# A change to a kernel

A Trainium2 kernel in raw Bass. Each change is traced through the code before it is run; then its result is given, and at the end why.

## The inputs

From the reference program:

~~~python
D_MODEL = 1024
BATCH = 1
SEQ = 512
DEPTH = 2
N_HEADS = 16
N_KV_GROUPS = 2
HEADS_PER_GROUP = N_HEADS // N_KV_GROUPS
HEAD_DIM = 64
N_KV_PARTS = 6
N_BRANCH = 3
L_CMP = 32
STRIDE_CMP = 16
L_SLC = 64
N_SEL = 16
WINDOW = 512
Q_CHUNK = 64
CONV_WIDTH = 31
FFN_HIDDEN = -(-(8 * D_MODEL) // (3 * 256)) * 256
EPS = 1e-6
NEG = -1e30
FORCE = 1e9
CHUNK = 64
N_MEM = 256
A_GROUPS = 4
A_GROUP_DIM = 128
A_WIDTH = A_GROUPS * A_GROUP_DIM
A_BLOCK = 128
FOX_HEADS = 8
FOX_HEAD_DIM = 64
FOX_WIDTH = FOX_HEADS * FOX_HEAD_DIM
Q_BLOCK = 128
POOL_WINDOWS = (2, 4, 8, 16)
POOL_GROUP_DIM = 128
POOL_WIDTH = len(POOL_WINDOWS) * POOL_GROUP_DIM
CONV_WIDTH_2 = 512
CONV_K = 3
MIX_WIDTH = 1024
EVEN_IN = 2 * A_WIDTH + 3 * FOX_WIDTH + FOX_HEADS
ODD_IN = POOL_WIDTH + 3 * CONV_WIDTH_2
XA_HEADS = 4
XA_HEAD_DIM = 128
XA_WIDTH = XA_HEADS * XA_HEAD_DIM
D_FF = -(-(8 * D_MODEL) // (3 * 256)) * 256
N_EVEN = (DEPTH + 1) // 2
N_ODD = DEPTH // 2
_drawn_inputs = setup_inputs
def setup_inputs(seed=0):
    out = dict(first_inputs(seed))
    for name, value in second_inputs(seed + 1).items():
        if name != "x":
            out[name + "_2"] = value
    return out
def setup_inputs(seed=0):
    import zlib
    import numpy as np
    out = dict(_drawn_inputs(seed))
    spreads = {}
    factors = {'a_ln_b': 2.719,
     'cmp_pos_k': 8.0,
     'b_norm': 3.994,
     'g_xa_2': 8.0,
     'g_mem_2': 5.565,
     'xa_gq_2': 8.0,
     'xa_gk_2': 8.0,
     'e_g_qn_2': 6.368,
     'e_g_kn_2': 5.733,
     'o_s_pool_2': 3.029}
    for name, (base, spread) in spreads.items():
        noise = np.random.default_rng([zlib.crc32(name.encode()), seed]).standard_normal(out[name].shape)
        drawn = base * np.exp(spread * noise) if base else spread * noise
        out[name] = __import__('jax').numpy.asarray(drawn.astype(out[name].dtype))
    for name, factor in factors.items():
        out[name] = (out[name] * factor).astype(out[name].dtype)
    return out
~~~

## The kernel

This version passes the check below. Parts that the changes do not touch are left out, as marked.

~~~python
from contextlib import ExitStack
import numpy as np
import concourse.bass as bass
from concourse import mybir
F32 = mybir.dt.float32
FR = mybir.dt.float32r
ALU = mybir.AluOpType
ACT = mybir.ActivationFunctionType
AXX = mybir.AxisListType.X
P = 128
S = 512
NT = S // P
# ... lines 13 to 17 left out
HEADS = 16
# ... lines 19 to 34 left out
COLUMNS = [
# ... lines 36 to 38 left out
    ("e_gq", 1), ("e_gk", 1), ("s_pool", 4), ("conv_w", 12), ("slopes", HEADS), ("seen", 1), ("halves", 2),
# ... lines 40 to 50 left out
        self.sem, self.total = sem, 0
# ... lines 52 to 211 left out
class Prepare(Stage):
# ... lines 213 to 216 left out
        self.squared, self.summed = c.flag("squared"), c.flag("summed")
# ... lines 218 to 220 left out
    def gpsimd(self, pool):
        c = self.c
        if self.norm:
            pool.wait_ge(self.norm.stat.sem, self.norm.stat0 + 1)
# ... lines 225 to 262 left out
class Norm(Stage):
    def __init__(self, c, source, now=False):
        self.c, self.source, self.now, self.step = c, source, now, 0
        c.last_norm = self
        self.stat, self.root, self.done = c.flag("stat"), c.flag("root_s"), c.flag("rstd_s")
        self.spread = c.flag("rstd_spread")
        self.stat0, self.root0, self.done0 = self.stat.reserve(1), self.root.reserve(1), self.done.reserve(2)
# ... lines 270 to 275 left out
    def sums(self, pe):
# ... lines 277 to 283 left out
        mm.then_inc(self.stat.sem, 1)
# ... lines 285 to 296 left out
    def scalar(self, act):
        c = self.c
        act.wait_ge(self.stat.sem, self.stat0 + 1)
# ... lines 300 to 308 left out
class DoubleNorm(Norm):
    BANK = 7
    def __init__(self, c, source):
        self.c, self.source, self.now, self.step = c, source, False, 0
        c.last_norm = self
        self.stat, self.root, self.done = c.flag("stat"), c.flag("root_s"), c.flag("rstd_s")
        self.spread = c.flag("rstd_spread")
        self.stat0, self.root0, self.first = self.stat.reserve(1), self.root.reserve(2), self.done.reserve(6)
        self.done0 = self.first + 4
        self.spread0 = self.spread.reserve(1)
        self.scaled = c.flag("x_scaled")
        self.one, self.two = c.small[:, 240:240 + NT], c.small[:, 244:244 + NT]
    def sums(self, pe):
# ... lines 322 to 331 left out
        mm.then_inc(self.stat.sem, 1)
# ... lines 333 to 341 left out
    def scalar(self, act):
        c = self.c
        act.wait_ge(self.stat.sem, self.stat0 + 1)
# ... lines 345 to 348 left out
    def vector(self, dve):
# ... lines 350 to 362 left out
        for m in range(KD):
            c.nc.vector.scalar_tensor_tensor(c.x[:, m, :], c.x[:, m, :], c.col("final_norm", m),
                                             c.psum[:, self.BANK, :], ALU.mult, ALU.mult).then_inc(self.scaled.sem, 1)
# ... lines 366 to 462 left out
class Residual(Stage):
# ... lines 464 to 476 left out
        self.squared, self.summed = c.flag("squared"), c.flag("summed")
# ... lines 478 to 528 left out
    def gpsimd(self, pool):
# ... lines 530 to 532 left out
        pool.wait_ge(self.norm.stat.sem, self.norm.stat0 + 1)
# ... lines 534 to 911 left out
class HeadSums(Stage):
    def __init__(self, c, name, tiles, heads, width, wait, buffers):
# ... lines 914 to 918 left out
        self.squares, self.stat = c.flag("hn_square"), c.flag("hn_stat")
        self.root, self.done = c.flag("hn_root"), c.flag("hn_inverse")
        self.s0, self.t0 = self.squares.reserve(n), self.stat.reserve(n)
# ... lines 922 to 925 left out
    def tensor(self, pe):
        c = self.c
        after(pe, self.root, self.r0)
        for t in range(len(self.tiles)):
# ... lines 930 to 933 left out
            mm.then_inc(self.stat.sem, 1)
# ... lines 935 to 938 left out
    def scalar(self, act):
        c = self.c
        act.wait_ge(self.stat.sem, self.t0 + len(self.tiles))
# ... lines 942 to 1182 left out
class Gates(Stage):
    N = 3 * HEADS
# ... lines 1185 to 1226 left out
class CompressedAttention(Stage):
    def __init__(self, c, q, kv, comp, gates, project):
        self.c, self.q, self.kv, self.comp, self.gates, self.project = c, q, kv, comp, gates, project
        self.bias = c.arena("cmp_bias", 38, [P, NT, HEADS, 32])
# ... lines 1231 to 1234 left out
        self.scored, self.exped, self.probs = c.flag("cs_scored"), c.flag("cs_exp"), c.flag("cs_prob")
# ... lines 1236 to 1262 left out
    def scalar(self, act):
        act.preload_act_table(ACT.Exp)
        for g in range(2):
            act.wait_ge(self.scored.sem, g + 1)
# ... lines 1267 to 1284 left out
    def score(self, dve, g):
# ... lines 1286 to 1292 left out
        dve.tensor_tensor(self.rows(g), self.rows(g), self.wide(0, g), ALU.subtract).then_inc(self.scored.sem, 1)
# ... lines 1294 to 1318 left out
    def vector(self, dve):
        for h, own, _ in self.rows():
            dve.wait_ge(self.high_done.sem, h + 1)
            dve.tensor_tensor(self.low[own], self.q[own], self.twice[h][own].bitcast(F32), ALU.subtract).then_inc(
                self.low_done.sem, 1)
    def gpsimd(self, pool):
        for h, own, other in self.rows():
            pool.wait_ge(self.high_done.sem, h + 1)
            pool.dma_start(self.twice[h][other], self.twice[h][own]).then_inc(self.copied.sem, 16)
class StackKeys(Stage):
    def __init__(self, c, kv, gates):
        self.c, self.kv, self.gates = c, kv, gates
        self.even = c.arena("keys_even", 60, [P, 4, S], FR)
        self.odd = c.arena("keys_odd", 0, [P, 4, S], FR)
        self.high, self.done = c.flag("k_high"), c.flag("k_stacked")
    def scalar(self, act):
        act.wait_ge(self.kv.key_copies.sem, 64)
        act.wait_ge(self.gates.turned.sem, 1)
        for k in range(4):
            act.activation(self.odd[:, k, :], self.kv.keys[:, k, :], ACT.Copy).then_inc(self.high.sem, 1)
    def evens(self, act):
        for k in range(4):
            act.wait_ge(self.done.sem, 2 * k + 1)
            act.activation(self.even[0:64, k, :], self.kv.keys[0:64, k, :], ACT.Copy).then_inc(self.high.sem, 1)
    def vector(self, dve):
        for k in range(4):
            keys = self.kv.keys[:, k, :]
            dve.wait_ge(self.high.sem, k + 1)
            dve.tensor_tensor(self.odd[0:64, k, :], keys[0:64], self.odd[0:64, k, :].bitcast(F32),
                              ALU.subtract).then_inc(self.done.sem, 1)
            dve.tensor_tensor(self.even[64:128, k, :], keys[64:128], self.odd[64:128, k, :].bitcast(F32),
                              ALU.subtract).then_inc(self.done.sem, 1)
class EvenKeys(Stage):
    def __init__(self, keys):
        self.keys = keys
    def scalar(self, act):
        self.keys.evens(act)
class BranchAttention(Stage):
    ROUNDS, SETS, TURNED, RING, BIASES = 4 * KD, 4, 2, 8, 3
    ORDER, LAID = (3, 2, 0, 1), (0, 1, 3, 2)
    TURN_LAG, OUT_LAG = 2, 3
    def __init__(self, c, stacked, keys, kv, comp, cmp_att, gates, distance, dist):
        self.c, self.stacked, self.keys, self.kv, self.comp = c, stacked, keys, kv, comp
        self.cmp, self.gates, self.distance, self.dist = cmp_att, gates, distance, dist
        wide = [c.place("probs_a", [P, 1024], offset=c.square_at), c.place("probs_b", [P, 1024], offset=c.up_at),
                c.arena("probs_c", 48, [P, 1024]), c.arena("probs_d", 52, [P, 1024])]
        second = [c.arena(f"probs_second{k}", 8 + k, [P, 256]) for k in range(self.SETS)]
        self.p = [(w[:, 896:1024], s[:], w[:, 512:896], w[:, 0:512]) for w, s in zip(wide, second)]
        turned = [c.arena(f"probs_turned{k}", 38 + 5 * k, [P, 1280]) for k in range(self.TURNED)]
        self.pt = [(t[:, 0:512], t[:, 512:896], t[:, 896:1152], t[:, 1152:1280]) for t in turned]
        self.biases = (c.pre[:, 0, :], c.pre[:, 1, :], c.ssq[:])
        self.parts = (c.arena("o_high", 72, [P, KD, S], FR), stacked.low)
        r = self.ROUNDS
        names = (("at_staged", HEADS), ("at_scores", 3 * r), ("at_scored", 4 * r), ("at_probs", 4 * r),
                 ("at_coef", 2 * r), ("at_fox", 4 * r), ("at_turned", 3 * r), ("at_copied", 3 * r), ("at_added", r),
                 ("at_out", r), ("o_high", KD), ("o_ready", KD))
        (self.biased, self.scores, self.scored, self.probs, self.coef, self.scaled, self.turned, self.copied,
         self.first, self.out, self.high, self.ready) = [c.flag(n) for n, _ in names]
        assert all(c.flag(n).reserve(count) == 0 for n, count in names)
        self.ready0 = 0
    def head(self, n):
        return 2 * (n // 4) + n % 2
    def branch(self, n):
        return n % 4 // 2
    def scored_at(self, n, i):
        return 4 * n + self.ORDER.index(i) + 1
    def score_bank(self, i):
        c = self.c
        return (c.psum[:, 1, 384:512], c.psum[:, 2, 0:256], c.psum[:, 1, 0:384], c.psum[:, 0, :])[i]
    def turn_bank(self, t):
        c = self.c
        return (c.psum[:, 3, :], c.psum[:, 4, 0:384], c.psum[:, 5, 0:256], c.psum[:, 4, 384:512])[t]
    def stat(self, k, n):
        at = 32 * k + 4 * (n % self.RING)
        return self.c.small[:, at:at + 4]
    def gpsimd(self, pool):
        c = self.c
        pool.wait_ge(self.dist.done.sem, self.dist.value())
        for k in range(self.BIASES):
            self.slope(pool, k)
# ... lines 1399 to 1408 stand in the diff
            pool.wait_ge(self.scored.sem, 4 * last + 4)
        pool.tensor_scalar(self.biases[head % self.BIASES], self.distance[:], self.c.col("slopes", head), None,
                           ALU.mult).then_inc(self.biased.sem, 1)
    def tensor(self, pe):
        pe.wait_ge(self.stacked.copied.sem, 32)
        pe.wait_ge(self.stacked.low_done.sem, 2)
        pe.wait_ge(self.keys.high.sem, 8)
        pe.wait_ge(self.keys.done.sem, 8)
        pe.wait_ge(self.kv.copied.sem, 2)
        pe.wait_ge(self.cmp.added.sem, 2)
        for s in range(self.ROUNDS + self.OUT_LAG):
            if s < self.ROUNDS:
                self.score(pe, s)
            if s < 2:
                self.cmp.turn(pe, s)
            if 0 <= s - self.TURN_LAG < self.ROUNDS:
                self.turn(pe, s - self.TURN_LAG)
            if 0 <= s - self.OUT_LAG:
                self.weigh(pe, s - self.OUT_LAG)
    def score(self, pe, n):
        c, h, b, pair = self.c, n % 2, self.branch(n), n // 4
        g, own = pair // 4, slice(64 * h, 64 * h + 64)
        keys = (self.keys.even, self.keys.odd)[h][:, 2 * b + g, :]
        for i in self.ORDER:
            out, t, width = self.score_bank(i), slice(i * P, (i + 1) * P), (i + 1) * P
            if n >= 1 and i != 0:
                pe.wait_ge(self.scored.sem, self.scored_at(n - 1, {3: 3, 2: 0, 1: 1}[i]))
            pe.matmul(out, self.stacked.twice[h][:, pair, t], keys[:, 0:width], start=True, stop=False,
                      skip_group_check=True)
            mm = pe.matmul(out, self.stacked.low[own, pair, t], keys[own, 0:width], start=False, stop=True,
                           skip_group_check=True)
            if i != 2:
                mm.then_inc(self.scores.sem, 1)
    def turn(self, pe, n):
        c = self.c
        if n == 0:
            pe.wait_ge(self.cmp.copied.sem, 4)
        pe.wait_ge(self.scaled.sem, 4 * n + 4)
        for t in self.LAID:
            out = self.turn_bank(t)
            if t == 0:
                after(pe, self.first, n)
            elif t != 3:
                after(pe, self.copied, 3 * (n - 1) + self.LAID.index(t) + (t == 1))
            for i in range(t, NT):
                mm = pe.transpose(out[:, (i - t) * P:(i - t + 1) * P], self.p[n % self.SETS][i][:, t * P:(t + 1) * P],
                                  c.sq["ident"][:])
            if t != 1:
                mm.then_inc(self.turned.sem, 1)
    def weigh(self, pe, n):
        c, h, b, pair = self.c, n % 2, self.branch(n), n // 4
        g, own = pair // 4, slice(64 * h, 64 * h + 64)
        acc = c.psum[:, 6 + pair % 2, :]
        if n % 4 == 0:
            after(pe, self.ready, pair - 1)
            at = slice(P * (pair % 2), P * (pair % 2) + P)
            pe.matmul(acc, self.comp.vc[:, g, at], self.cmp.pt[:, pair // 2, :], start=True, stop=False,
                      skip_group_check=True)
        for t in self.LAID:
            if t == 0:
                pe.wait_ge(self.first.sem, n + 1)
            else:
                pe.wait_ge(self.copied.sem, 3 * n + self.LAID.index(t))
            mm = pe.matmul(acc[own, t * P:S], self.kv.values[:, b, t, 64 * g:64 * g + 64], self.pt[n % self.TURNED][t],
                           start=False, stop=(n % 4 >= 2 and t == self.LAID[-1]), skip_group_check=True)
        mm.then_inc(self.out.sem, 1)
    def scalar(self, act):
        act.preload_act_table(ACT.Exp)
        for s in range(self.ROUNDS + self.TURN_LAG):
            if s < self.ROUNDS:
                for i in self.ORDER:
                    p = self.p[s % self.SETS][i]
                    act.wait_ge(self.scored.sem, self.scored_at(s, i))
                    act.activation(p, p, ACT.Exp, bias=self.stat(0, s)[:, i:i + 1], scale=-1.0,
                                   accum_out=self.stat(1, s)[:, i:i + 1]).then_inc(self.probs.sem, 1)
            n = s - self.TURN_LAG
            if n >= 0:
                for t in self.LAID[1:]:
                    act.wait_ge(self.turned.sem, 3 * n + {1: 2, 3: 2, 2: 3}[t])
                    after(act, self.out, n - self.TURNED + 1)
                    act.activation(self.pt[n % self.TURNED][t], self.turn_bank(t), ACT.Copy).then_inc(
                        self.copied.sem, 1)
            n = s - self.OUT_LAG
            if n >= 0 and n % 4 == 3:
                self.keep_high(act, n // 4)
        self.keep_high(act, KD - 1)
    def keep_high(self, act, pair):
        act.wait_ge(self.out.sem, 4 * pair + 4)
        act.activation(self.parts[0][:, pair, :], self.c.psum[:, 6 + pair % 2, :], ACT.Copy).then_inc(self.high.sem, 1)
    def vector(self, dve):
        c = self.c
        dve.wait_ge(self.cmp.probs.sem, 2)
        for s in range(self.ROUNDS + self.OUT_LAG):
            if s < self.ROUNDS:
                self.bias_and_max(dve, s)
            if 0 <= s - 1 < self.ROUNDS:
                n = s - 1
                dve.wait_ge(self.probs.sem, 4 * n + 4)
                dve.reciprocal(self.stat(2, n), self.stat(1, n)).then_inc(self.coef.sem, 1)
                dve.wait_ge(self.coef.sem, 2 * n + 1)
# ... lines 1509 to 1514 stand in the diff
                after(dve, self.out, n - self.TURNED + 1)
                dve.tensor_copy(self.pt[n % self.TURNED][0], self.turn_bank(0)).then_inc(self.first.sem, 1)
            n = s - self.OUT_LAG
            if n >= 0 and n % 4 == 3:
                pair = n // 4
                dve.wait_ge(self.high.sem, pair + 1)
                dve.tensor_tensor(self.parts[1][:, pair, :], c.psum[:, 6 + pair % 2, :],
                                  self.parts[0][:, pair, :].bitcast(F32), ALU.subtract).then_inc(self.ready.sem, 1)
    def bias_and_max(self, dve, n):
        head = self.head(n)
        for i in self.ORDER:
            width = (i + 1) * P
            if n % 4 < 2:
                dve.wait_ge(self.biased.sem, head + 1)
            after(dve, self.turned, 3 * (n - self.SETS) + 3)
            dve.wait_ge(self.scores.sem, 3 * n + {3: 1, 2: 2, 0: 2, 1: 3}[i])
            dve.tensor_copy(self.stat(4, n)[:, i:i + 1], self.c.eps[:])
            dve.tensor_tensor_reduce(self.p[n % self.SETS][i], self.score_bank(i),
                                     self.biases[head % self.BIASES][:, S - width:S], -1.0, BIG, ALU.add, ALU.min,
                                     self.stat(0, n)[:, i:i + 1]).then_inc(self.scored.sem, 1)
class CausalAttention(Stage):
    RING, PROBS = 4, 8
    SCORE_BANKS, TURN_BANKS = (4, 5, 6, 3), (7, 0)
    LAG = 4
    def __init__(self, c, name, kind, q, tiles_, where, **more):
        self.c, self.kind, self.q, self.tiles, self.more = c, kind, q, tiles_, more
        self.branches = 2 if kind == "sparse" else 1
        self.units = [(h, b, i) for h in range(2) for b in range(self.branches) for i in range(NT)]
        self.U = len(self.units)
        a = where
        self.scores_sb = [c.arena(f"{name}_sc{k}", a[0] + 2 * k, [P, S]) for k in range(self.RING)]
        self.probs_sb = [c.arena(f"{name}_pr{k}", a[1] + 2 * k, [P, S]) for k in range(self.PROBS)]
        self.pt_sb = [c.arena(f"{name}_pt{k}", kib, [P, S]) for k, kib in enumerate(a[2])]
        self.qs = c.up
        self.ks = c.pre[:, 0, :]
        if kind == "sparse":
            self.q_high = c.place("staged_high", [P, 2, S], FR, offset=c.up_at)
            self.q_low = c.place("staged_low", [P, 2, S], FR, offset=c.square_at)
        self.bias = c.pre
        names = ("at_staged", "at_scores", "at_scored", "at_probs", "at_turned", "at_copied", "at_out", "at_added",
                 "at_coef", "at_fox")
        (self.staged, self.scores, self.scored, self.probs, self.turned, self.copied, self.out, self.added,
         self.coef, self.foxed) = [c.flag(n) for n in names]
        n = tiles_ * self.U
        self.b0 = {s: s.reserve(n) for s in (self.scores, self.scored, self.probs, self.turned, self.copied,
                                             self.out, self.added)}
        self.per_stage = 6 if kind == "sparse" else 3
        self.first_stage = 3 if kind == "sparse" else 2
        self.staged0 = self.staged.reserve(self.per_stage * tiles_)
        self.coef0 = self.coef.reserve(2 * n if kind == "sparse" else n)
        self.fox0 = self.foxed.reserve(n) if kind == "fox" else 0
    def v(self, signal, it, u):
        return self.b0[signal] + u + 1 + self.U * it
    def turns(self, eng, body):
        steps, per = range(self.U), self.tiles // 2 if self.kind == "sparse" else self.tiles
        for g in range(self.tiles // per):
            body(g * per, (g, max(g - 1, 0)), steps, g == 0)
            with eng.Fori(g * per + 1, (g + 1) * per) as it:
                body(it, (g, g), steps, False)
        body(self.tiles - 1, (g, g), range(self.U, self.U + self.LAG + 3), False)
    def small(self, k, u):
        return self.c.small[:, 16 * k + u % self.U:16 * k + u % self.U + 1]
    def tensor(self, pe):
        c, U, ring = self.c, self.U, self.RING
        sparse = self.kind == "sparse"
        self.more["wait_tensor"](pe)
        def body(it, groups, steps, first):
            for s in steps:
                u = s - self.LAG
                if u < U and (u >= 0 or not first):
                    i = self.units[u % U][2]
                    bank = self.TURN_BANKS[u % 2]
                    pe.wait_ge(self.probs.sem, self.v(self.probs, it, u))
                    if u >= 2 or not first:
                        pe.wait_ge(self.copied.sem, self.v(self.copied, it, u - 2))
                    for t in range(i + 1):
                        mm = pe.transpose(c.psum[:, bank, t * P:(t + 1) * P],
                                          self.probs_sb[u % self.PROBS][:, t * P:(t + 1) * P], c.sq["ident"][:])
                    mm.then_inc(self.turned.sem, 1)
                u = s - self.LAG - 2
# ... lines 1595 to 1606 left out
                if s < U:
# ... lines 1608 to 1610 left out
                    if s >= ring or not first:
                        pe.wait_ge(self.scored.sem, self.v(self.scored, it, s - ring))
# ... lines 1613 to 1625 left out
    def stage(self, act, it, first, h):
        c, U = self.c, self.U
        if self.kind == "sparse":
            if not first:
                act.wait_ge(self.scored.sem, self.v(self.scored, it, (h + 1) * U // 2 - 1 - U))
# ... lines 1631 to 1645 left out
    def scalar(self, act):
# ... lines 1647 to 1649 left out
        def body(it, groups, steps, first):
            for s in steps:
# ... lines 1652 to 1663 left out
                if s < U:
                    width = (self.units[s][2] + 1) * P
                    act.wait_ge(self.scored.sem, self.v(self.scored, it, s))
# ... lines 1667 to 1672 left out
    def vector(self, dve):
        c, U, ring = self.c, self.U, self.RING
        self.more["wait_vector"](dve)
        def body(it, groups, steps, first):
            for s in steps:
# ... lines 1678 to 1682 left out
                if inside:
                    if s >= U:
                        dve.wait_ge(self.probs.sem, self.v(self.probs, it, u))
                    dve.reciprocal(self.small(2, u), self.small(1, u)).then_inc(self.coef.sem, 1)
# ... lines 1687 to 1691 left out
    def score(self, dve, it, s, first):
# ... lines 1693 to 1703 left out
        if self.kind == "sparse":
            dve.tensor_copy(self.small(4, s), c.eps[:])
            dve.tensor_tensor_reduce(out, scores, self.bias[:, h, S - width:S], -1.0, BIG, ALU.add,
                                     ALU.min, self.small(0, s)).then_inc(self.scored.sem, 1)
        else:
# ... lines 1709 to 1715 left out
            dve.tensor_reduce(self.small(0, s), out, AXX, ALU.min).then_inc(self.scored.sem, 1)
    def gate(self, dve, it, u):
        h, b, i = self.units[u % self.U]
        at = it * 2 + ((b + 1) * HEADS + h - (2 if u < 0 else 0))
        dve.wait_ge(self.coef.sem, self.coef0 + 2 * u + 1 + 2 * self.U * it)
        dve.tensor_tensor(self.small(3, u), self.small(2, u), self.more["gates"][:, i, bass.ds(at, 1)],
                          ALU.mult).then_inc(self.coef.sem, 1)
    def add(self, dve, it, u, g):
# ... lines 1724 to 1729 left out
        if self.kind == "sparse":
            dve.wait_ge(self.coef.sem, self.coef0 + 2 * u + 2 + 2 * U * it)
            dve.scalar_tensor_tensor(o, acc, self.small(3, u), o, ALU.mult, ALU.add).then_inc(self.added.sem, 1)
        else:
            dve.wait_ge(self.coef.sem, self.coef0 + u + 1 + U * it)
# ... lines 1735 to 1751 left out
        self.squared, self.summed, self.root, self.normed = [c.flag(n) for n in names]
# ... lines 1753 to 1777 left out
class SpatialGate(Stage):
# ... lines 1779 to 1784 left out
    def gpsimd(self, pool):
        pool.wait_ge(self.us.norm.stat.sem, self.us.norm.stat0 + 1)
# ... lines 1787 to 1829 left out
        (self.zed, self.absed, self.exped, self.lned, self.lf, self.summed, self.kept) = [c.flag(n) for n in names]
# ... lines 1831 to 1998 left out
class Memory(Stage):
    def __init__(self, c, layer, wait, mixer):
# ... lines 2001 to 2008 left out
        (self.loaded, self.squared, self.summed, self.stat, self.root, self.normed, self.high,
         self.ready) = [c.flag(x) for x in names]
        self.s = [s.reserve(k) for s, k in ((self.loaded, 16), (self.squared, KD), (self.summed, KD + 1),
                                            (self.stat, 1), (self.root, 1), (self.normed, KD + 1), (self.high, KD),
# ... lines 2013 to 2025 left out
    def tensor(self, pe):
# ... lines 2027 to 2029 left out
        pe.matmul(c.psum[:, 6, 0:MEM], c.sq["mean"][:], self.sum[:], start=True, stop=True).then_inc(self.stat.sem, 1)
    def scalar(self, act):
        c = self.c
        act.wait_ge(self.stat.sem, self.s[3] + 1)
# ... lines 2034 to 2372 left out
def constants():
# ... lines 2374 to 2377 left out
    slopes = 2.0 ** (-8.0 * (np.arange(HEADS) + 1) / HEADS)
# ... lines 2379 to 2391 left out
    return f, np.broadcast_to(slopes.astype(np.float32)[None, :], (P, HEADS)), (p >= LCMP - 1).astype(np.float32)
# ... lines 2393 to 2455 left out
~~~

## The check

Each version is built for the chip and then run in the instruction-level simulator with its race detector on. The run must end, and the outputs must be finite and agree with the reference within bounds. A version can fail by a data race, a semaphore race, a deadlock, NaN or inf, wrong values, a read of memory that it has not written, or a refusal by the build. The simulator fills memory that was never written with NaN and refuses most reads of bytes that still belong to an earlier tile.

## Change 1, to the kernel above

~~~diff
--- before.py
+++ after.py
@@ -1399,10 +1399,8 @@
         for n in range(self.ROUNDS):
             if n >= 2 and self.head(n) != self.head(n - 1) and n % 4 >= 2 and self.head(n) + self.BIASES < HEADS:
                 self.slope(pool, self.head(n) + self.BIASES)
-            for i in self.ORDER:
-                p = self.p[n % self.SETS][i]
-                pool.wait_ge(self.coef.sem, 2 * n + 2)
-                pool.tensor_scalar(p, p, self.stat(3, n)[:, i:i + 1], None, ALU.mult).then_inc(self.scaled.sem, 1)
+        pool.wait_ge(self.biased.sem, HEADS)
+        pool.wait_ge(self.scored.sem, 4 * self.ROUNDS)
     def slope(self, pool, head):
         if head >= self.BIASES:
             last = 4 * ((head - self.BIASES) // 2) + 2 + (head - self.BIASES) % 2
@@ -1509,6 +1507,10 @@
                 column = (self.branch(n) + 1) * HEADS + self.head(n)
                 dve.tensor_tensor(self.stat(3, n), self.stat(2, n), self.gates.gates[:, :, column], ALU.mult).then_inc(
                     self.coef.sem, 1)
+                dve.wait_ge(self.coef.sem, 2 * n + 2)
+                for i in self.ORDER:
+                    p = self.p[n % self.SETS][i]
+                    dve.tensor_scalar(p, p, self.stat(3, n)[:, i:i + 1], None, ALU.mult).then_inc(self.scaled.sem, 1)
             n = s - self.TURN_LAG
             if 0 <= n < self.ROUNDS:
                 dve.wait_ge(self.turned.sem, 3 * n + 1)
~~~

### Trace

1. Hunk by hunk.
 - `gpsimd`: the four `pool.tensor_scalar(p, p, self.stat(3, n)...)` per round and their `coef` wait go. After the loop come waits on `biased` for HEADS and on `scored` for 4*ROUNDS. Touched: probability buffers `self.p`, `stat(3, n)`, semaphores `coef`, `scaled`, `biased`, `scored`.
 - `vector`: after the `stat(3, n)` product, DVE waits for `coef` 2n+2 and does the four multiplications in `ORDER`, each incrementing `scaled`. Same buffers and indices.

2. Pool's remaining loop. `head(n) = 2*(n//4) + n%2`, and ROUNDS = 4*KD. The `slopes` column has 16 entries, and the heads cover 0..15 when KD is 8 (D_MODEL 1024 over 128), so ROUNDS = 32. `slope` runs for k = 0, 1, 2, then at n = 2 (head 0, slope 3), n = 3 (slope 4), n = 6 (slope 5), up to n = 26 (head 12, slope 15). At n = 27 head 13+3 = 16 is refused. That makes 3+13 = 16 increments of `biased`, whose base is asserted 0. The new wait for 16 is reachable.

3. Without the per-round pacing, can Pool overwrite a bias slot early? Slope 3 has `last` = 4*0+2+0 = 2 and waits for `scored` 12, the end of round 2, the last reader of head 0. Slope 4 has last = 3 and waits for 16. Slope 15: head-3 = 12, last = 26, wait 108; head 12 is used at rounds 24 and 26. The wait `pool.wait_ge(self.scored.sem, 4 * last + 4)` protects each slot by itself, so the removed `coef` wait was not needed for it. Readers enter through `dve.wait_ge(self.biased.sem, head + 1)` in the first two rounds of each four; the later two follow on DVE.

4. The final wait, `scored` 128: `bias_and_max` gives four increments per round, hence 128 after round 31. Nothing in rounds 0..31 needs Pool beyond slope 15, so this wait cannot close a cycle.

5. Inputs of the moved operation. `p` is written last by ACT: `act.activation(p, p, ACT.Exp...).then_inc(self.probs.sem, 1)`. DVE has already executed `dve.wait_ge(self.probs.sem, 4 * n + 4)`: 4 for n = 0, 64 for n = 15, 128 for n = 31. `stat(3, n)` is written by DVE itself. The Trainium skill's VectorE page warns that the pipeline drain does not make a same-engine read after write safe, a pointer scalar in particular. The added `dve.wait_ge(self.coef.sem, 2 * n + 2)` follows the product's increment (reciprocal 2n+1, product 2n+2), so that hazard closes.

6. Consumers of `p`. PE `turn` waits `self.scaled.sem` for 4n+4; DVE supplies exactly four per round, 128 in all, in order on one queue, with no other incrementer in this stage. Reuse: round n+4 writes the same set after `after(dve, self.turned, 3 * (n - self.SETS) + 3)`. For n = 4 that is 3, met by t = 2, the last of `LAID`, after all of round 0's transposes. The in-place multiplication precedes them through `scaled`.

7. Does putting the multiplication in DVE's queue make a cycle? DVE trip s = 0: scores of round 0 only. s = 1: `bias_and_max(1)`, then probs of 0, scale 0 (`scaled` 4). s = 2: `bias_and_max(2)`, scale 1, then `turned` 1 for round 0. PE at s = 2 does `score(2)` and then `turn(0)`, needing `scaled` 4, already given at DVE trip 1. Middle, s = 16: DVE scales 15, then waits for turn 14; PE's turn 14 needs `scaled` 60, given at trip 15. ACT reaches the exponentials of 15 after copies of round 12, whose `turned` and `out` depend on earlier PE trips (12's turn at PE trip 14, out of 11 at 14). Last, s = 32: scale 31, then turn 30; s = 33: turn 31 needs 128, already given. No cycle.

8. Legality. `p` is fp32 SBUF; out and in coincide exactly, so the partial-overlap hazard of VectorE's two-port mode does not arise. All operands start at partition 0. `self.stat(3, n)[:, i:i + 1]` is a [P, 1] fp32 scalar. `stat` columns end at 32*4+32 = 160, unchanged; round n+8 reuses the slot in DVE order with waits between.

9. Pool now leaves the stage after `scored` 128 rather than `coef` 64. Could a later Pool stage touch memory still in use? PE's last reads of `p` were never covered by `coef` 64. Newly uncovered are the last exponentials, reciprocal and gate reads. `Residual.gpsimd` shows a wait on `norm.stat`, but lines 530-532 and its summing lines are left out, as is the stage order, so this stays a small unresolved risk. The bias slots `c.pre` and `c.ssq` are covered by the two new waits.

10. Weighing: counts, reuse and queue order close. The riskiest new access is DVE's read of `stat(3, n)` straight after writing it, closed by `dve.wait_ge(self.coef.sem, 2 * n + 2)`. What remains is Pool's earlier exit into unprinted lines. The forecast is a pass.

Verdict before the run: it passes the check (chance of passing: 88 in 100).

### Result

The version passed the check. It also gave the right result on a Trainium2 chip.

## Why change 1 passed

A near version failed with a data race:

~~~text
RaceCondition: Single-core race (core 0)
WRITE(ssq_58) without proper synchronization with prior op WRITE(ssq_58) which is Pool instruction #84, but this WRITE is only synchronized with Pool instructions through #83.
Prior Instruction I-1491 :  PL TensorScalarPtr wait:S[at_scored]>=96 out=[dt.float32@ssq_58_set:[[512, 128], [1, 512]]] in=[dt.float32@distance_107_set:[[512, 128], [1, 512]], dt.float32@cols_62_set+444:[[457, 128], [1, 1]]] op0=AluOpType.mult reverse0=False op1=AluOpType.bypass reverse1=False apply_transpose=False is_tensor_scalar_addr=False is_scalar_tensor_tensor=False is_tensor_tensor_scan=False negate_second_output=False  update:S[at_staged]++1
[cut]
~~~

From that version to this one:

~~~diff
--- before.py
+++ after.py
@@ -1400,4 +1400,6 @@
             if n >= 2 and self.head(n) != self.head(n - 1) and n % 4 >= 2 and self.head(n) + self.BIASES < HEADS:
                 self.slope(pool, self.head(n) + self.BIASES)
+        pool.wait_ge(self.biased.sem, HEADS)
+        pool.wait_ge(self.scored.sem, 4 * self.ROUNDS)
     def slope(self, pool, head):
         if head >= self.BIASES:
~~~

The real risk is the write of the bias slots at the stage's end. Removing `pool.wait_ge(self.coef.sem, 2 * n + 2)` also removed an order: in the earlier kernel the last wait, `coef` 64, followed DVE's `biased` waits up to 16, so every slope write was finished when Pool passed it. The two waits added after the loop replace that: `pool.wait_ge(self.biased.sem, HEADS)` covers all 16 slope writes, and `pool.wait_ge(self.scored.sem, 4 * self.ROUNDS)` the 128 reductions that read them.

The near version lacks just those two waits. Its message names the earlier write: `wait:S[at_scored]>=96` gives `last` = 23, hence head 14, and 14 % 3 = 2 selects `c.ssq`. A later write of `ssq` was ordered only through Pool instruction #83, not #84. The message is cut and the later instruction is not named; likely it belongs to a following stage that reuses `ssq`.

The rule comes from the message: on Pool, an overwrite must be ordered after the earlier write's completion. The GPSIMD page agrees that completion gates only what waits on the semaphore, and that consecutive Pool instructions are no barrier between cores. The near version on a chip: not run.

The trace in hindsight. The forecast was right. The close that matters is step 9, "covered by the two new waits", resting on the counts 16 and 128 in steps 2 and 4; it asserts this without following the slope write into a later overwrite of `ssq`. The last step ranks another access as riskiest.

Step 7 is false in "out of 11 at 14": for n = 12, `after(act, self.out, n - self.TURNED + 1)` asks for 11, which round 10 meets at PE trip 13. The helper's body is left out, so that reading is likely; the finding stands.

Step 9's doubt over Pool's earlier exit rested on left-out lines. The pass settles it for the simulator's race check; the chip run showed a right result.

To carry over. When a change removes a Pool loop's waits, check whether they also ordered Pool's earlier writes before a later stage's reuse of those buffers, and find the wait on their completion that replaces them.
